# A change to a kernel

A Trainium2 kernel in Tile for eight cores. Each change is traced through the code before it is run; then its result is given, and at the end why.

## The inputs

From the reference program:

~~~python
D_MODEL = 1024
BATCH = 1
SEQ = 256
DEPTH = 2
DEC_BATCH = 1
DEC_SEQ = 1024
PAST_LEN = 512
GRID_W = 64
D_MIX = 2 * D_MODEL
A_INNER = D_MIX // 2
A_HEAD_DIM = 64
A_HEADS = A_INNER // A_HEAD_DIM
A_GROUPS = 4
A_HPG = A_HEADS // A_GROUPS
A_D_STATE = 128
A_GN = A_GROUPS * A_D_STATE
A_CONV = 4
A_CONV_CH = A_INNER + 2 * A_GN
A_CHUNK = 128
A_IN = A_INNER + A_CONV_CH + 2 * A_HEADS
B_CH = D_MIX // 2
B_CONV = 31
B_IN = 3 * B_CH
L0_IN = A_IN + B_IN
L0_OUT = A_INNER + B_CH
C_WIDTH = D_MIX
C_GROUPS = 16
C_GROUP_DIM = C_WIDTH // C_GROUPS
C_CHUNK = 128
L1_IN = 3 * C_WIDTH
ALPHA = (2 * DEPTH) ** 0.25
BETA = (8 * DEPTH) ** -0.25
LN_EPS = 1e-5
RMS_EPS = 1e-5
POS_BASE = 10000.0
kernel_name = "hybrid_ssd_conformer_gmlp_diffusion_step"
_first_inputs = setup_float32
_narrow_inputs = setup_float32
~~~

The reference program's inputs, by name, type and shape, before any split over the cores:

~~~text
x_prompt: bfloat16 [1, 256, 1024]
x_sample: bfloat16 [1, 1024, 1024]
state_ssd_fwd_l0: bfloat16 [1, 16, 64, 128]
state_ssd_bwd_l0: bfloat16 [1, 16, 64, 128]
c: bfloat16 [1, 1024]
c_ctx: bfloat16 [1024]
ada_w_l0: bfloat16 [1024, 3072]
ada_b_l0: bfloat16 [3072]
w_in_l0: bfloat16 [1024, 6176]
a_conv_w_l0: bfloat16 [4, 2048]
a_conv_b_l0: bfloat16 [2048]
a_dt_bias_f_l0: bfloat16 [16]
a_dt_bias_b_l0: bfloat16 [16]
a_log_f_l0: bfloat16 [16]
a_log_b_l0: bfloat16 [16]
a_d_l0: bfloat16 [16]
a_norm_w_l0: bfloat16 [1024]
b_conv_w_l0: bfloat16 [31, 1024]
b_conv_b_l0: bfloat16 [1024]
b_ln_g_l0: bfloat16 [1024]
b_ln_b_l0: bfloat16 [1024]
w_out_l0: bfloat16 [2048, 1024]
ln_g_l0: bfloat16 [1024]
ln_b_l0: bfloat16 [1024]
ada_w_l1: bfloat16 [1024, 3072]
ada_b_l1: bfloat16 [3072]
w_in_l1: bfloat16 [1024, 6144]
c_ln_g_l1: bfloat16 [2048]
c_ln_b_l1: bfloat16 [2048]
c_ws_l1: bfloat16 [16, 128, 128]
c_bs_l1: bfloat16 [16, 128]
w_out_l1: bfloat16 [2048, 1024]
ln_g_l1: bfloat16 [1024]
ln_b_l1: bfloat16 [1024]
~~~

## The kernel

This version passes the check below. Parts that the changes do not touch are left out, as marked.

~~~python
import numpy as np
# ... lines 2 to 7 stand in the diff
OP = mybir.AluOpType
RG = [list(range(8))]
ALPHA = 4.0 ** 0.25
EPS = 1e-5
CORES = ("core_a", "core_b", "hbm")
def input_shard_spec():
    return {
        "ada_w_l0": (None, CORES),
        "ada_w_l1": (None, CORES),
        "ada_b_l0": (CORES,),
        "ada_b_l1": (CORES,),
        "state_ssd_fwd_l0": (None, CORES, None, None),
        "state_ssd_bwd_l0": (None, CORES, None, None),
        "a_dt_bias_f_l0": (CORES,),
# ... lines 22 to 28 left out
def _bf(a):
    import jax.numpy as jnp
    return np.asarray(jnp.asarray(a, dtype=jnp.float32).astype(jnp.bfloat16))
def _consts():
# ... lines 33 to 35 left out
    le = (i[:, None] <= i[None, :])
    ge = (i[:, None] >= i[None, :])
    eye = (i[:, None] == i[None, :])
    masks = np.concatenate([gt, lt, le, ge, eye], axis=1).astype(np.float32)
# ... lines 40 to 50 left out
def kernel(tc, ins, outs):
    nc = tc.nc
    ins = {k: v[:] for k, v in ins.items()}
    outs = [o[:] for o in outs]
    pid = nc.partition_id()
# ... lines 56 to 58 left out
    def after(inst, *prev, sync=True):
        cls = mybir.DependencyClass.Sync if sync else mybir.DependencyClass.NoSync
        for p in prev:
            if p is not None:
                tc.add_manual_dep(inst.ins, p.ins.name, mybir.DependencyInfo(cls, mybir.DependencyReason.DATA), reason="order")
    def W(name, cols, w):
        return ins[name].rearrange("(k p) n -> p k n", p=128)[:, :, cols:cols + w]
    from contextlib import ExitStack
    es = ExitStack()
    with es:
        cp = es.enter_context(tc.sbuf_pool(name="const", bufs=1))
        pp = es.enter_context(tc.psum_pool(name="ps", bufs=1))
        sp = es.enter_context(tc.sbuf_pool(name="small", bufs=2))
        t1 = es.enter_context(tc.sbuf_pool(name="tok", bufs=1))
        wop = es.enter_context(tc.sbuf_pool(name="wo", bufs=1, side="right"))
        def ps(tag="mm", shape=(128, 512), dt=F32, bufs=3):
            return pp.tile(list(shape), dt, name=tag, tag=tag, bufs=bufs)
# ... lines 76 to 82 left out
        adab = [cp.tile([1, 384], BF, name=f"adab{l}") for l in range(2)]
        crow = cp.tile([16, 128], BF, name="crow")
        masks = cp.tile([128, 5, 128], BF, name="masks")
        M_GT, M_LT, M_LE, M_GE, EYE = (masks[:, m, :] for m in range(5))
        pos = ap.tile([80, 2048], BF, name="pos")
        w0 = xp.tile([128, 8, 900], BF, name="w0")
        wsrc = ins["w_in_l0"].rearrange("(k p) n -> p k n", p=128)
        bcol = pid // 2
        offs = [3104 + pid * 128, 4128 + pid * 128, 5152 + pid * 128, 1024 + pid * 128,
                2048 + bcol * 128, 2560 + bcol * 128, pid * 128]
        def load_w0(m, eng):
            eng.dma_start(out=w0[:, :, 128 * m:128 * m + 128], in_=wsrc[:, :, bass.ds(offs[m], 128)])
        xpr = ins["x_prompt"].rearrange("o (c p) n -> p (o c) n", p=128)
        xsa = ins["x_sample"].rearrange("o (c p) n -> p (o c) n", p=128)
        xtg = [ap.tile([128, n, 1024], BF, name=f"xtok{i}") for i, n in enumerate((2, 4, 4))]
        q_ = nc.sync
        q_.dma_start(out=adaw[0][:], in_=ins["ada_w_l0"].rearrange("(k p) n -> p k n", p=128))
        nc.scalar.dma_start(out=crow[0:8, :], in_=ins["c_ctx"].rearrange("(k p) -> k p", p=128))
        nc.scalar.dma_start(out=crow[8:16, :], in_=ins["c"].rearrange("o (k p) -> (o k) p", p=128))
        nc.scalar.dma_start(out=masks[:], in_=masks_d[:, :].rearrange("p (m f) -> p m f", m=5))
        nc.scalar.dma_start(out=adab[0][:], in_=ins["ada_b_l0"].rearrange("(o n) -> o n", o=1))
        q_.dma_start(out=xtg[0][:], in_=xpr)
        load_w0(3, q_)
        ones = cp.tile([128, 128], BF, name="ones")
        nc.vector.memset(ones[:], 1.0)
        vr = cp.tile([128, 128], BF, name="vr")
        nc.vector.memset(vr[:], 0.0)
        wbr = cp.tile([32, 128], BF, name="wbr")
        nc.vector.memset(wbr[:], 0.0)
        hrow = cp.tile([1, 10], BF, name="hrow")
        brow = cp.tile([1, 256], BF, name="brow")
        st_in = l0.tile([128, 2, 128], BF, name="st_in")
        cofs = [pid * 128, 1024 + bcol * 128, 1536 + bcol * 128]
        small = []
        for j, nm in enumerate(("a_dt_bias_f_l0", "a_dt_bias_b_l0", "a_log_f_l0", "a_log_b_l0", "a_d_l0")):
            small.append((hrow[:, 2 * j:2 * j + 2], ins[nm].rearrange("(o n) -> o n", o=1)))
        for j in range(3):
            small.append((vr[32 + 4 * j:36 + 4 * j, :], ins["a_conv_w_l0"][:, bass.ds(cofs[j], 128)]))
            small.append((vr[44 + j:45 + j, :], ins["a_conv_b_l0"][bass.ds(cofs[j], 128)].rearrange("(o n) -> o n", o=1)))
        for j in range(2):
            small.append((brow[:, 128 * j:128 * j + 128], ins["a_conv_b_l0"][bass.ds(cofs[j], 128)].rearrange("(o n) -> o n", o=1)))
        small.append((vr[47:48, :], ins["b_conv_b_l0"].rearrange("(o n) -> o n", o=1)))
        for j, nm in enumerate(("b_ln_g_l0", "b_ln_b_l0", "a_norm_w_l0", "ln_g_l0", "ln_b_l0", "ln_g_l1", "ln_b_l1")):
            small.append((vr[48 + 8 * j:56 + 8 * j, :], ins[nm].rearrange("(k p) -> k p", p=128)))
        small.append((vr[104:120, :], ins["c_ln_g_l1"].rearrange("(k p) -> k p", p=128)))
        for k4 in range(8):
            nj = 4 if k4 < 7 else 3
            small.append((wbr[4 * k4:4 * k4 + 4, 0:32 * nj].rearrange("q (j c) -> q j c", c=32),
                          ins["b_conv_w_l0"][4 * k4:4 * k4 + nj, :].rearrange("j (q c) -> q j c", c=32)))
# ... lines 132 to 160 left out
        o1024 = cp.tile([128, 128], BF, name="o1024")
# ... lines 162 to 164 left out
        zrow = cp.tile([1, 512], BF, name="zrow")
# ... lines 166 to 172 left out
        def adaln(l):
            pa = ps("pcs", (128, 6), bufs=2)
# ... lines 175 to 181 left out
            with tc.collective(replica_groups=RG, stream="s0", shared_outs=[al[:]], sems=1) as cc:
                inc = cc.remote_dma_broadcast_einops(al[:], mine[:], remote_sem=cc.sems[0], repeat="R p f -> S p R f")
                cc.wait_inc(cc.sems[0], inc, acquire=[al[:]])
# ... lines 185 to 191 left out
        def evac(out, in_):
            nev[0] += 1
            if nev[0] % 2:
                return nc.vector.tensor_copy(out, in_)
            return nc.scalar.activation(out, in_, ACT.Copy)
        sh0, sc0, ga0 = ada0
        TB = ((0, 256), (256, 512), (768, 512))
        def xT(gi):
# ... lines 200 to 210 left out
            for k in range(8):
                p = ps()
                nc.tensor.matmul(p[:], pos[:, 128 * k:128 * k + 128], pos[:, 1024 + t0 - 256:1024 + t0 + 256], start=True, stop=True, skip_group_check=True)
                for q in range(n // 128):
                    nc.tensor.matmul(p[:, 128 * q:128 * q + 128], xtg[gi][:, q, 128 * k:128 * k + 128], EYE,
                                     start=False, stop=True, skip_group_check=True)
                if k % 2:
                    nc.vector.tensor_scalar(hT[:, k, t0:t0 + n], p[:], sc0[:, k, 1:2], sh0[:, k, 1:2], OP.mult, OP.add)
                else:
                    nc.scalar.activation(hT[:, k, t0:t0 + n], p[:], ACT.Identity, scale=sc0[:, k, 1:2], bias=sh0[:, k, 1:2])
        xT(0)
        pv = ps("pcs", (128, 160), BF, bufs=2)
        nc.tensor.transpose(pv[:, 0:128], vr[:], EYE)
        nc.tensor.transpose(pv[:, 128:160], wbr[:], EYE[0:32, 0:32])
        vc = cp.tile([128, 160], F32, name="vc")
        nc.vector.tensor_copy(vc[:], pv[:])
        ph = ps("pcs", (128, 10), bufs=2)
        nc.tensor.matmul(ph[:], ones[0:1, :], hrow[:], start=True, stop=True)
        hb = cp.tile([128, 10], F32, name="hb")
        nc.vector.tensor_copy(hb[:], ph[:])
        dga = xp.tile([128, 12, 128], BF, name="dga")
        for k in range(12):
            nc.gpsimd.tensor_scalar(dga[:, k, :], EYE, vc[:, 32 + k:33 + k], None, OP.mult)
        dI = l0.tile([128, 2, 128], BF, name="dI")
        for h in range(2):
            nc.gpsimd.tensor_scalar(dI[:, h, :], EYE, hb[:, 8 + h:9 + h], None, OP.mult)
        q32 = cp.tile([128, 32], BF, name="q32")
        with nc.allow_low_precision("0/1"):
            nc.vector.tensor_reduce(q32[:], EYE.rearrange("p (b t) -> p t b", b=4), mybir.AxisListType.X, OP.add)
        dgb = xp.tile([128, 8, 4, 32], BF, name="dgb")
        wbh = cp.tile([128, 32], BF, name="wbh")
        nc.vector.tensor_scalar(wbh[:], vc[:, 128:160], 0.5, None, OP.mult)
        nc.gpsimd.tensor_tensor(dgb[:].rearrange("p k q c -> p (k q) c"), wbh[:].unsqueeze(2).broadcast_to([128, 32, 32]),
                                q32[:].unsqueeze(1).broadcast_to([128, 32, 32]), OP.mult)
        x0a = t1.tile([128, 8, 160], BF, name="xa", tag="xa", bufs=1)
        def own_tokens():
            for k0 in (0, 4):
                p = ps(shape=(128, 4, 128))
                for k in range(4):
                    cs = slice(128 * (k0 + k), 128 * (k0 + k) + 128)
                    nc.tensor.matmul(p[:, k, :], xo_s[:, cs], EYE, start=True, stop=False)
                    nc.tensor.matmul(p[:, k, :], pos[:, cs], sel_o[:], start=False, stop=True)
                nc.scalar.activation(x0a[:, k0:k0 + 4, 32:160], p[:], ACT.Copy, scale=ALPHA)
            p = ps(shape=(128, 8, 32))
            for k in range(8):
                nc.tensor.matmul(p[:, k, :], xo_p[:, 128 * k:128 * k + 128], EYE[0:32, 0:32], start=True, stop=True)
            nc.scalar.activation(x0a[:, :, 0:32], p[:], ACT.Copy, scale=ALPHA)
        def proj(m, t0, n):
            p = ps()
# ... lines 260 to 272 left out
        pdt = ps("pcs", (128, 10, 4), bufs=2)
# ... lines 274 to 281 left out
        def in_proj(t0, n):
            for j in range(3):
                p = proj(3 + j, t0, n)
                evac(raw[j][:, RO(t0):RO(t0) + n], p[:, 0:n])
            for c in range(t0 // 128, (t0 + n) // 128):
                for k in range(8):
                    nc.tensor.matmul(pdt[:, c, :], hT[:, k, 128 * c:128 * c + 128], w0[:, k, 896:900], start=(k == 0), stop=False)
                nc.tensor.matmul(pdt[:, c, :], ones[0:1, :], hrow[:, 0:4], start=False, stop=True)
        def conv4(t0, n):
            for j in (1, 2):
                p = ps()
# ... lines 293 to 295 left out
                last_silu.append(nc.scalar.activation(bcT[j - 1][:, t0:t0 + n], p[:, 0:n], ACT.Silu, bias=vc[:, 44 + j:45 + j]))
            for cp2 in range(t0 // 256, (t0 + n) // 256):
                p = ps(shape=(128, 2, 256))
                for q in range(2):
                    c = 2 * cp2 + q
                    o = RO(128 * c)
                    for j in range(2):
                        for k in range(4):
                            nc.tensor.matmul(p[:, q, 128 * j:128 * j + 128], raw[j][:, o + k - 2:o + k + 126], dga[:, 4 * j + k, :], start=(k == 0), stop=False)
                        nc.tensor.matmul(p[:, q, 128 * j:128 * j + 128], ones[0:1, :], brow[:, 128 * j:128 * j + 128], start=False, stop=True)
                last_silu.append(nc.scalar.activation(xsB[:, 2 * cp2:2 * cp2 + 2, :], p[:], ACT.Silu))
# ... lines 307 to 315 left out
        after(spl, *last_silu, sync=False)
        aneg = l0.tile([128, 4], F32, name="aneg")
        ae = nc.scalar.activation(aneg[:], hb[:, 4:8], ACT.Exp)
        after(ae, spl, sync=False)
        dta = l0.tile([128, 10, 4], F32, name="dta")
        nc.vector.scalar_tensor_tensor(dta[:], dt[:], -1.0, aneg[:].unsqueeze(1).broadcast_to([128, 10, 4]), OP.mult, OP.mult)
        own_tokens()
        ada1 = adaln(1)
        ada = [ada0, ada1]
        esa.close()
        wo0 = wop.tile([128, 16, 1024], BF, name="wo", tag="wo", bufs=1)
        so0 = ins["w_out_l0"].rearrange("(k p) n -> p k n", p=128)
        so1 = ins["w_out_l1"].rearrange("(k p) n -> p k n", p=128)
        s1 = ins["w_in_l1"].rearrange("(k p) n -> p k n", p=128)
        for q in range(4):
            nc.sync.dma_start(out=wo0[:, 4 * q:4 * q + 4, :], in_=so0[:, 4 * q:4 * q + 4, :])
        for k in range(8):
# ... lines 333 to 338 stand in the diff
        nc.gpsimd.memset(upad[:, 0:16], 0.0)
        nc.gpsimd.memset(upad[:, 272:288], 0.0)
        nc.gpsimd.memset(upad[:, 1312:1332], 0.0)
        gsrc = l0.tile([128, 8, 160], BF, name="gsrc")
        usrc = l0.tile([128, 8, 160], BF, name="usrc")
        uall = l0.tile([128, 8, 160], BF, name="uall")
        gall = l0.tile([128, 8, 160], BF, name="gall")
        sz = l0.tile([128, 1280], BF, name="sz")
        def tanh_of(p, n):
            th = sp.tile([128, 512], BF, name="th")
            after(nc.scalar.activation(th[:, 0:n], p[:, 0:n], ACT.Tanh, scale=0.5), spl, sync=False)
            return th
        def zp(i):
# ... lines 352 to 354 left out
            nc.vector.scalar_tensor_tensor(sz[:, t0:t0 + n], th[:, 0:n], 1.0, p[:, 0:n], OP.add, OP.mult)
        def glu(i):
# ... lines 357 to 359 left out
            nc.vector.scalar_tensor_tensor(upad[:, UO(t0):UO(t0) + n], th[:, 0:n], 1.0, p[:, 0:n], OP.add, OP.mult)
# ... lines 361 to 364 left out
        def conv31(i):
            t0, n = TB[i]
            p = ps()
# ... lines 368 to 371 left out
            nc.scalar.activation(a2a_view(usrc, t0, n), tokv(p[:, 0:n], t0, n), ACT.Identity, bias=vc[:, 47:48])
        def gatep(i):
# ... lines 374 to 376 left out
            nc.vector.scalar_tensor_tensor(a2a_view(gsrc, t0, n), tokv(th[:, 0:n], t0, n), 1.0, tokv(p[:, 0:n], t0, n), OP.add, OP.mult)
        def a2a_u():
            with tc.collective(replica_groups=RG, stream="u", shared_outs=[uall[:], gall[:]], sems=2) as cc:
                for k, (d, s) in enumerate(((uall, usrc), (gall, gsrc))):
                    inc = cc.remote_dma_broadcast_einops(d[:], s[:], remote_sem=cc.sems[k], rearrange="R p S f -> S p R f")
                    cc.wait_inc(cc.sems[k], inc, acquire=[d[:]])
# ... lines 383 to 385 left out
        pst = ps("pcs", (128, 2, 128), BF, bufs=2)
        for d in range(2):
            nc.tensor.transpose(pst[:, d, :], st_in[:, d, :], EYE)
        H, Hb = [None, None], [None, None]
        seen = set()
        def unit(d, c):
            e_col = 127 if d == 0 else 0
            cs = slice(128 * c, 128 * c + 128)
            first, last = {0: (0, 1), 1: (1, 0)}[d], {0: (1, 9), 1: (0, 2)}[d]
            if c == (0, 1)[d]:
                H[d] = Hb[d] = None
            if c == (2, 9)[d]:
                H[d] = S_.tile([128, 128], F32, name="H", tag=f"H{d}")
                nc.vector.tensor_copy(H[d][:], pst[:, d, :])
                Hb[d] = S_.tile([128, 128], BF, name="Hb", tag=f"Hb{d}")
                nc.vector.tensor_copy(Hb[d][:], pst[:, d, :])
            rh = S_.tile([128, 2, 128], BF, name="rh", tag="rh")
            nc.gpsimd.tensor_tensor(rh[:], masks[:, 2 + d, :].unsqueeze(1).broadcast_to([128, 2, 128]),
                                    dta[:, c, 2 * d:2 * d + 2].unsqueeze(2).broadcast_to([128, 2, 128]), OP.mult)
            p = ps("le", (128, 2, 2, 128), bufs=2)
            nc.tensor.matmul(p[:, 0], M_GT if d == 0 else M_LT, rh[:], start=True, stop=True)
            nc.tensor.matmul(p[:, 1], ones[:], rh[:], start=True, stop=True)
            LE = S_.tile([128, 2, 2, 128], BF, name="LE", tag="LE")
            nc.scalar.activation(LE[:], p[:], ACT.Exp)
            pcs = ps("pcs", (128, 2, 128), bufs=2)
            nc.tensor.matmul(pcs[:, 0, :], BT[:, cs], CT[:, cs], start=True, stop=True)
            cbm = S_.tile([128, 128], BF, name="cbm", tag="cbm")
            nc.vector.tensor_tensor(cbm[:], pcs[:, 0, :], masks[:, 2 + d, :], OP.mult)
            M = S_.tile([128, 2, 128], BF, name="M", tag="M")
            nc.vector.tensor_tensor(M[:], LE[:, 0], cbm[:].unsqueeze(1).broadcast_to([128, 2, 128]), OP.mult)
            ce = S_.tile([128, 2, 128], BF, name="ce", tag="ce")
            nc.vector.tensor_tensor(ce[:], LE[:, 1], CT[:, cs].unsqueeze(1).broadcast_to([128, 2, 128]), OP.mult)
            xs_c = xsB[:, c, 0:128].rearrange("p (h f) -> p h f", h=2)
            xd = S_.tile([128, 2, 64], BF, name="xd", tag="xd")
            nc.gpsimd.tensor_tensor(xd[:], xs_c, dt[:, c, 2 * d:2 * d + 2].unsqueeze(2).broadcast_to([128, 2, 64]), OP.mult)
            need_state = not (c == last[1])
            if need_state:
                xdd = S_.tile([128, 2, 64], BF, name="xdd", tag="xdd")
                nc.vector.tensor_tensor(xdd[:], xd[:], LE[:, 0, :, e_col].unsqueeze(2).broadcast_to([128, 2, 64]), OP.mult)
                nc.tensor.matmul(pcs[:, 1, :], xsB[:, c, 128:256], xdd[:].rearrange("p h f -> p (h f)"), start=True, stop=True)
            py = ps("py", (128, 128), bufs=1)
            second = c in seen
            seen.add(c)
            if second:
                nc.tensor.matmul(py[:], EYE, ypart[:, c, :], start=True, stop=True, skip_group_check=True)
            for h in range(2):
                o = py[64 * h:64 * h + 64, :]
                mm = [(xd[:, h, :], M[:, h, :])]
                if d == 0:
                    mm.append((xsB[:, c, 64 * h:64 * h + 64], dI[:, h, :]))
                if Hb[d] is not None:
                    mm.append((Hb[d][:, 64 * h:64 * h + 64], ce[:, h, :]))
                for n_, (a, b) in enumerate(mm):
                    nc.tensor.matmul(o, a, b, start=(n_ == 0 and not second), stop=(n_ == len(mm) - 1), skip_group_check=second)
            if second:
                nc.vector.tensor_tensor(a2a_view(ysrc, 128 * c, 128), tokv(py[:], 128 * c, 128), tokv(sz[:, cs], 128 * c, 128), OP.mult)
            else:
                nc.scalar.activation(ypart[:, c, :], py[:], ACT.Copy)
            if need_state:
                Hn = S_.tile([128, 128], F32, name="H", tag=f"H{d}")
                if H[d] is None:
                    nc.vector.tensor_copy(Hn[:], pcs[:, 1, :])
                else:
                    for h in range(2):
                        hs = slice(64 * h, 64 * h + 64)
                        nc.vector.scalar_tensor_tensor(Hn[:, hs], H[d][:, hs], LE[:, 1, h, e_col:e_col + 1], pcs[:, 1, hs], OP.mult, OP.add)
                if c == last[0]:
                    nc.gpsimd.tensor_copy(hfin[:, d, :], Hn[:])
                else:
                    Hb[d] = S_.tile([128, 128], BF, name="Hb", tag=f"Hb{d}")
                    nc.vector.tensor_copy(Hb[d][:], Hn[:])
                H[d] = Hn
        zp(0)
        for (d, c) in ((0, 0), (1, 1)):
            unit(d, c)
        glu(0)
        glu(1)
        for (d, c) in ((0, 1), (1, 0)):
            unit(d, c)
        glu(2)
        shifts()
        pf = ps("pcs", (128, 2, 128), BF, bufs=2)
        for d in range(2):
# ... lines 469 to 475 stand in the diff
            for fn, i in filler[2 * s_:2 * s_ + 2]:
# ... lines 477 to 482 stand in the diff
            inc = cc.remote_dma_broadcast_einops(yall[:], ysrc[:], remote_sem=cc.sems[0], rearrange="R p S f -> S p R f")
# ... lines 484 to 510 stand in the diff
            nc.vector.tensor_scalar(y[:].bitcast(I32), v.bitcast(I32), -0.5, float(0x5f3759df), OP.mult, OP.add)
            for it in range(3):
                nc.vector.tensor_tensor(a[:], v, y[:], OP.mult)
                nc.vector.scalar_tensor_tensor(a[:], a[:], -0.5, y[:], OP.mult, OP.mult)
                if it < 2:
                    y2 = pool.tile(shp, F32, name="nwy", tag="nwy", bufs=2)
                    nc.vector.scalar_tensor_tensor(y2[:], a[:], 1.5, y[:], OP.add, OP.mult)
# ... lines 518 to 546 stand in the diff
        nc.vector.tensor_scalar(hq[:], vc[:, 48:64], 0.25, None, OP.mult)
        uth = t0p.tile([128, 8, 160], BF, name="uth")
        for b in range(8):
            nc.scalar.activation(uth[:, b, :], ub[:, b, :], ACT.Tanh, scale=hg[:, b:b + 1], bias=hg[:, 8 + b:9 + b])
            nc.vector.tensor_scalar(ub[:, b, :], ub[:, b, :], hq[:, b:b + 1], hq[:, 8 + b:9 + b], OP.mult, OP.add)
# ... lines 552 to 558 stand in the diff
            p = ps("le", (128, 2, 160), bufs=2)
            for q in range(2):
# ... lines 561 to 598 stand in the diff
        sh1, sc1, ga1 = ada[1]
        lng, lnb = vc[:, 72:80], vc[:, 80:88]
        mg = t1.tile([128, 8, 2], F32, name="mg")
        mb = t1.tile([128, 8, 2], F32, name="mb")
        nc.gpsimd.tensor_tensor(mg[:], sc1[:], lng.unsqueeze(2).broadcast_to([128, 8, 2]), OP.mult)
        nc.gpsimd.tensor_tensor(mb[:], sc1[:], lnb.unsqueeze(2).broadcast_to([128, 8, 2]), OP.mult)
# ... lines 605 to 642 stand in the diff
                nc.tensor.matmul(pvp[32 * b:32 * b + 32, :], h1[:, k, 0:32], w1[1][:, k, 512 * b:512 * b + 512], start=(k == 0), stop=(k == 7),
                                 tile_position=(0, 32 * b))
        bst = l1.tile([128, 6], F32, name="bst")
        nc.vector.bn_stats(bst[:], pvp[:])
        mvp = l1.tile([128, 2], F32, name="mvp")
        nc.vector.bn_aggr(mvp[:], bst[:])
        mm2 = l1.tile([128, 2], F32, name="mm2")
        nc.vector.tensor_copy(mm2[:, 0:1], mvp[:, 0:1])
        nc.vector.scalar_tensor_tensor(mm2[:, 1:2], mvp[:, 0:1], mvp[:, 0:1], mvp[:, 1:2], OP.mult, OP.add)
        qs = l1.tile([128, 4, 32], F32, name="qs")
        nc.vector.tensor_scalar(qs[:], q32[:].unsqueeze(1).broadcast_to([128, 4, 32]), 0.25, None, OP.mult)
        pq = ps("pcs", (128, 2), bufs=2)
        nc.tensor.matmul(pq[:], qs[:].rearrange("p b t -> p (b t)"), mm2[:], start=True, stop=True)
        mq = l1.tile([128, 2], F32, name="mq")
        nc.vector.tensor_copy(mq[:], pq[:])
        vq = l1.tile([128, 2], F32, name="vq")
        nc.vector.tensor_tensor(vq[:, 0:1], mq[:, 0:1], mq[:, 0:1], OP.mult)
        nc.vector.tensor_tensor(vq[:, 0:1], mq[:, 1:2], vq[:, 0:1], OP.subtract)
        nc.vector.tensor_scalar(vq[:, 0:1], vq[:, 0:1], 0.0, EPS, OP.max, OP.add)
        rsqrt(vq[:, 1:2], vq[:, 0:1], l1, True)
        vhp = l1.tile([128, 512], BF, name="vhp")
        nc.vector.tensor_scalar(vhp[:], pvp[:], mq[:, 0:1], vq[:, 1:2], OP.subtract, OP.mult)
        vdram = nc.dram_tensor("vprompt", [8 * 128 * 512], BF)
        vd = vdram[:]
        vmine = nc.dram_tensor("vmine", [128 * 512], BF)
        nc.sync.dma_start(out=vmine[:].rearrange("(p f) -> p f", p=128), in_=vhp[:])
# ... lines 669 to 684 stand in the diff
            pvs.append(p)
        mvs = l1.tile([128, 2], F32, name="mvs")
        nc.vector.bn_aggr(mvs[:], bs4[:].rearrange("p b s -> p (b s)"))
        rs_ = l1.tile([128, 2], F32, name="rs_")
        nc.vector.tensor_scalar(rs_[:, 1:2], mvs[:, 1:2], EPS, None, OP.add)
        rsqrt(rs_[:, 0:1], rs_[:, 1:2], l1, True)
        nc.vector.scalar_tensor_tensor(rs_[:, 1:2], mvs[:, 0:1], -1.0, rs_[:, 0:1], OP.mult, OP.mult)
        for b in range(4):
            if b % 2:
                nc.vector.tensor_scalar(vh[:, 512 * b:512 * b + 512], pvs[b][:], mvs[:, 0:1], rs_[:, 0:1], OP.subtract, OP.mult)
            else:
                nc.scalar.activation(vh[:, 512 * b:512 * b + 512], pvs[b][:], ACT.Identity, scale=rs_[:, 0:1], bias=rs_[:, 1:2])
        ug = l1.tile([128, 16, 160], BF, name="ug")
        trip = [(0, 3), (3, 3), (6, 3), (9, 3), (12, 3), (15, 1)]
        for (b0, nb) in trip:
            pg = ps("mm", (128, 3, 160))
            for b in range(nb):
                for k in range(8):
                    nc.tensor.matmul(pg[:, b, :], w1[2][:, k, 128 * (b0 + b):128 * (b0 + b) + 128], h1[:, k, :], start=(k == 0), stop=(k == 7))
            sg = sp.tile([128, 3, 160], BF, name="sg")
            nc.scalar.activation(sg[:, 0:nb, :], pg[:, 0:nb, :], ACT.Silu)
            pu = ps("mm", (128, 3, 160))
            for b in range(nb):
                for k in range(8):
                    nc.tensor.matmul(pu[:, b, :], w1[0][:, k, 128 * (b0 + b):128 * (b0 + b) + 128], h1[:, k, :], start=(k == 0), stop=(k == 7))
            nc.vector.tensor_tensor(ug[:, b0:b0 + nb, :], pu[:, 0:nb, :], sg[:, 0:nb, :], OP.mult)
        ss = l1.tile([128, 16, 160], BF, name="ss")
        for (b0, nb) in trip:
            p = ps("le", (128, 3, 160), bufs=2)
            for b in range(nb):
                gi = b0 + b
                nc.tensor.matmul(p[:, b, 32:160], vh[:, 128 * gi:128 * gi + 128], wT[:, gi, :], start=True, stop=True)
# ... lines 717 to 740 stand in the diff
~~~

## The check

Each version is built for the chip and then run in the instruction-level simulator with its race detector on. The run must end, and the outputs must be finite and agree with the reference within bounds. A version can fail by a data race, a semaphore race, a deadlock, NaN or inf, wrong values, a read of memory that it has not written, or a refusal by the build. The simulator fills memory that was never written with NaN and refuses most reads of bytes that still belong to an earlier tile. Tile gives a tile its slot at its first write; tiles of one tag take their slots in the order in which the code first writes them, while other ready work may be reordered; a deadlock over slots is found when the kernel is built.

## Change 1, to the kernel above

~~~diff
--- before.py
+++ after.py
@@ -2,6 +2,8 @@
 from concourse import mybir
 import concourse.bass as bass
 import concourse.tile as tile
+from concourse.libnrt import PhysicalAddress, logical_to_physical_core_id
+from concourse.replica_groups import get_dma_mask_from_physical
 BF = mybir.dt.bfloat16
 F32 = mybir.dt.float32
 ACT = mybir.ActivationFunctionType
@@ -333,6 +335,31 @@
             nc.vector.tensor_scalar(wo0[:, k, :], wo0[:, k, :], vc[:, 64 + k:65 + k], None, OP.mult)
         esS = ExitStack()
         S_ = esS.enter_context(tc.sbuf_pool(name="ssd", bufs=3, reuse_waits="tile"))
+        ws = S_.tile([128, 16, 128], BF, name="ws", bufs=1)
+        nc.sync.dma_start(out=ws[:], in_=ins["c_ws_l1"].rearrange("g i j -> i g j"))
+        bB = S_.tile([128, 2048], BF, name="bB", bufs=1)
+        nc.sync.dma_start(out=bB[:], in_=ins["c_ln_b_l1"].rearrange("(o n) -> o n", o=1).broadcast_to([128, 2048]))
+        bs = S_.tile([16, 128], BF, name="bs", bufs=1)
+        nc.sync.dma_start(out=bs[:], in_=ins["c_bs_l1"])
+        wT = cp.tile([128, 16, 128], BF, name="wT")
+        sb_ = cp.tile([128, 16, 160], BF, name="sbias")
+        wTp = cp.tile([128, 16, 32], BF, name="wTp")
+        poff = (pid % 4) * 32
+        def spatial_weights():
+            for q in range(2):
+                p = ps("le", (128, 8, 128), BF, bufs=2)
+                for b in range(8):
+                    nc.tensor.transpose(p[:, b, :], ws[:, 8 * q + b, :], EYE)
+                evac(wT[:, 8 * q:8 * q + 8, :], p[:])
+            nc.gpsimd.tensor_copy(wTp[:], wT[:, :, bass.ds(poff, 32)])
+            for q in range(4):
+                p = ps("pcs", (128, 4, 128), bufs=2)
+                for b in range(4):
+                    gi = 4 * q + b
+                    nc.tensor.matmul(p[:, b, :], bB[:, 128 * gi:128 * gi + 128], wT[:, gi, :], start=True, stop=False)
+                    nc.tensor.matmul(p[:, b, :], EYE[0:16, gi:gi + 1].broadcast_to([16, 128]), bs[:], start=False, stop=True)
+                evac(sb_[:, 4 * q:4 * q + 4, 32:160], p[:])
+            nc.gpsimd.tensor_copy(sb_[:, :, 0:32], sb_[:, :, bass.ds(poff + 32, 32)])
         upad = xp.tile([128, 1332], BF, name="upad")
         U4 = xp.tile([128, 4, 1328], BF, name="U4")
         UO = lambda t0: 16 + t0 if t0 < 256 else 288 + t0 - 256
@@ -469,7 +496,7 @@
             nc.tensor.transpose(pf[:, d, :], hfin[:, d, :], EYE)
         hmine = l0.tile([128, 2, 128], BF, name="hmine")
         nc.scalar.activation(hmine[:], pf[:], ACT.Copy)
-        filler = [(zp, 1), (zp, 2), (gatep, 0), (gatep, 1), (gatep, 2), (conv31, 0), (conv31, 1), (conv31, 2)]
+        filler = [(gatep, 0), (gatep, 1), (gatep, 2), (zp, 1), (zp, 2), (conv31, 0), (conv31, 1), (conv31, 2)]
         for s_ in range(8):
             unit(0, 2 + s_)
             unit(1, 9 - s_)
@@ -477,6 +504,7 @@
                 fn(i)
             if s_ == 3:
                 a2a_u()
+        spatial_weights()
         yall = l0.tile([128, 8, 160], BF, name="yall")
         hall = l0.tile([128, 8, 256], BF, name="hall")
         with tc.collective(replica_groups=RG, stream="s2", shared_outs=[yall[:], hall[:]], sems=2) as cc:
@@ -484,27 +512,22 @@
             cc.wait_inc(cc.sems[0], inc, acquire=[yall[:]])
             inc = cc.remote_dma_broadcast_einops(hall[:], hmine[:].rearrange("p d n -> p (d n)"), remote_sem=cc.sems[1], repeat="R p f -> S p R f")
             cc.wait_inc(cc.sems[1], inc, acquire=[hall[:]])
-        for d in range(2):
-            nc.sync.dma_start(out=outs[2 + d].rearrange("o h p n -> (o h p) n").rearrange("(r q) n -> q r n", q=128),
-                              in_=hall[:, :, 128 * d:128 * d + 128])
         esS.close()
         esx.close()
         t0p = es0.enter_context(tc.sbuf_pool(name="t0", bufs=1, reuse_waits="tile"))
         w1p = es.enter_context(tc.sbuf_pool(name="w1v", bufs=1, side="right", reuse_waits="tile"))
         w1 = [None] * 3
-        def load_w1(b, pool):
+        def load_w1(b, pool, behind=None):
             w1[b] = pool.tile([128, 8, 2048], BF, name=f"w1_{b}", tag=f"w1_{b}", bufs=1)
             for k in range(0, 8, 2):
-                nc.sync.dma_start(out=w1[b][:, k:k + 2, :], in_=s1[:, k:k + 2, 2048 * b:2048 * b + 2048])
+                after(nc.sync.dma_start(out=w1[b][:, k:k + 2, :], in_=s1[:, k:k + 2, 2048 * b:2048 * b + 2048]), behind)
         load_w1(1, w1p)
-        def rsqrt(out, v, pool, newton):
+        def rsqrt(out, v, pool, newton=False):
             shp = list(v.shape)
             if not newton:
                 t = pool.tile(shp, F32, name="rq", tag="rq", bufs=1)
-                i = nc.scalar.activation(t[:], v, ACT.Sqrt)
-                with nc.allow_low_precision("bf16 factor"):
-                    nc.vector.reciprocal(out, t[:])
-                return i
+                nc.scalar.activation(t[:], v, ACT.Ln)
+                return nc.scalar.activation(out, t[:], ACT.Exp, scale=-0.5)
             y = pool.tile(shp, F32, name="nwy", tag="nwy", bufs=2)
             a = pool.tile(shp, F32, name="nwa", tag="nwa", bufs=1)
             I32 = mybir.dt.int32
@@ -518,29 +541,29 @@
                     y = y2
                 else:
                     nc.vector.scalar_tensor_tensor(out, a[:], 1.5, y[:], OP.add, OP.mult)
-        def stats(src, sq, pool, newton=False):
-            p = ps("le", (128, 2, 160), bufs=2)
-            for b in range(8):
-                nc.tensor.matmul(p[:, 0, :], o1024[:], src[:, b, :], start=(b == 0), stop=(b == 7))
-            for b in range(8):
-                nc.tensor.matmul(p[:, 1, :], o1024[:], sq[:, b, :], start=(b == 0), stop=(b == 7))
-            mean = pool.tile([128, 160], F32, name="mean", tag="mean", bufs=1)
-            nc.vector.tensor_copy(mean[:], p[:, 0, :])
-            m2 = pool.tile([128, 160], F32, name="m2", tag="m2", bufs=1)
-            nc.vector.tensor_tensor(m2[:], mean[:], mean[:], OP.mult)
+        def rstd_mr(p, n, pool, newton=False):
+            m2 = pool.tile([128, n], F32, name="m2", tag="m2", bufs=1)
+            nc.scalar.activation(m2[:], p[:, 0, :], ACT.Square)
             nc.vector.tensor_tensor(m2[:], p[:, 1, :], m2[:], OP.subtract)
-            rstd = pool.tile([128, 160], BF, name="rstd", tag="rstd", bufs=1)
+            rstd = pool.tile([128, n], BF, name="rstd", tag="rstd", bufs=1)
             nc.vector.tensor_scalar(m2[:], m2[:], 0.0, EPS, OP.max, OP.add)
             rsqrt(rstd[:], m2[:], pool, newton)
-            return mean, rstd
-        def bc8(t):
-            return t[:].unsqueeze(1).broadcast_to([128, 8, 160])
+            mr = pool.tile([128, n], BF, name="mr", tag="mr", bufs=1)
+            nc.vector.tensor_tensor(mr[:], p[:, 0, :], rstd[:], OP.mult)
+            return rstd, mr
+        def bc(t, nb):
+            return t[:].unsqueeze(1).broadcast_to([128, nb, t.shape[-1]])
         usq = t0p.tile([128, 8, 160], BF, name="sq", tag="sq")
         nc.gpsimd.tensor_tensor(usq[:], uall[:], uall[:], OP.mult)
-        mean, rstd = stats(uall, usq, t0p, newton=True)
+        pst = ps("le", (128, 2, 160), bufs=2)
+        for b in range(8):
+            nc.tensor.matmul(pst[:, 0, :], o1024[:], uall[:, b, :], start=(b == 0), stop=(b == 7))
+        for b in range(8):
+            nc.tensor.matmul(pst[:, 1, :], o1024[:], usq[:, b, :], start=(b == 0), stop=(b == 7))
+        rstd, mr = rstd_mr(pst, 160, t0p, newton=True)
         ub = t0p.tile([128, 8, 160], BF, name="ub")
-        nc.vector.tensor_tensor(ub[:], uall[:], bc8(mean), OP.subtract)
-        nc.vector.tensor_tensor(ub[:], ub[:], bc8(rstd), OP.mult)
+        nc.vector.tensor_tensor(ub[:], uall[:], bc(rstd, 8), OP.mult)
+        nc.vector.tensor_tensor(ub[:], ub[:], bc(mr, 8), OP.subtract)
         hg = t0p.tile([128, 16], F32, name="hg")
         nc.vector.tensor_scalar(hg[:], vc[:, 48:64], 0.5, None, OP.mult)
         hq = t0p.tile([128, 16], F32, name="hq")
@@ -552,7 +575,8 @@
         nc.vector.tensor_tensor(ub[:], ub[:], gall[:], OP.mult)
         nc.vector.scalar_tensor_tensor(ub[:], uth[:], 1.0, ub[:], OP.add, OP.mult)
         ysq = t0p.tile([128, 8, 160], BF, name="sq", tag="sq")
-        nc.vector.tensor_tensor(ysq[:], yall[:], yall[:], OP.mult)
+        yfirst = nc.vector.tensor_tensor(ysq[:, 0:4, :], yall[:, 0:4, :], yall[:, 0:4, :], OP.mult)
+        nc.scalar.activation(ysq[:, 4:8, :], yall[:, 4:8, :], ACT.Square)
         yr = t0p.tile([128, 4, 160], BF, name="yr")
         yv = t0p.tile([128, 4, 160], F32, name="yv")
         for gg in range(2):
@@ -561,38 +585,50 @@
                 for b in range(2):
                     nc.tensor.matmul(p[:, q, :], o256[:], ysq[:, 4 * gg + 2 * q + b, :], start=(b == 0), stop=(b == 1))
             nc.vector.tensor_scalar(yv[:, 2 * gg:2 * gg + 2, :], p[:], 4 * EPS, None, OP.add)
-        rsqrt(yr[:], yv[:], t0p, False)
+        rsqrt(yr[:], yv[:], t0p)
         yn = t0p.tile([128, 8, 160], BF, name="yn")
         nc.vector.tensor_tensor(yn[:].rearrange("p (g b) t -> p g b t", g=4), yall[:].rearrange("p (g b) t -> p g b t", g=4),
                                 yr[:].unsqueeze(2).broadcast_to([128, 4, 2, 160]), OP.mult)
-        def out_ln(wo, kin, x_res, gate, pool):
-            groups = ((0, 3), (3, 3), (6, 2))
+        def out_ln(wo, kin, x_res, gate, pool, c0, n, groups, tags, newton=False):
             accs = []
             for gi, (b0, nb) in enumerate(groups):
-                p = pp.tile([128, 3, 160], F32, name="acc", tag="mm", bufs=3)
-                nc.tensor.matmul(p[:, 0:nb, :], zrow[:, 0:128], zrow[:, 0:160 * nb], start=True, stop=True, skip_group_check=True)
+                p = pp.tile([128, nb, n], F32, name="acc", tag=tags[gi][0], bufs=tags[gi][1])
+                nc.tensor.matmul(p[:], zrow[:, 0:128], zrow[:, 0:n * nb], start=True, stop=True, skip_group_check=True)
                 accs.append((p, b0, nb))
-            for ki, (kt, kk, wk) in enumerate(kin):
-                for (p, b0, nb) in accs:
+            r = pool.tile([128, 8, n], BF, name="r", tag="r", bufs=2)
+            sq = pool.tile([128, 8, n], BF, name="sq", tag="sq", bufs=1)
+            pst = ps("le", (128, 2, n), bufs=2)
+            nc.tensor.matmul(pst[:], zrow[:, 0:128], zrow[:, 0:2 * n], start=True, stop=True, skip_group_check=True)
+            h = len(kin) // 2
+            for (p, b0, nb), ks in [(a, kin[0:h]) for a in accs] + [(a, kin[h:]) for a in accs]:
+                last = ks[-1] is kin[-1]
+                for i, (kt, kk, wk) in enumerate(ks):
                     for b in range(nb):
-                        nc.tensor.matmul(p[:, b, :], wo[:, wk, 128 * (b0 + b):128 * (b0 + b) + 128], kt[:, kk, :],
-                                         start=False, stop=(ki == len(kin) - 1), skip_group_check=True)
-            r = pool.tile([128, 8, 160], BF, name="r", tag="r", bufs=1)
-            for (p, b0, nb) in accs:
+                        nc.tensor.matmul(p[:, b, :], wo[:, wk, 128 * (b0 + b):128 * (b0 + b) + 128], kt[:, kk, c0:c0 + n],
+                                         start=False, stop=(last and i == len(ks) - 1), skip_group_check=True)
+                if not last:
+                    continue
                 for b in range(nb):
                     for (a, z, cnd) in ((0, 32, 0), (32, 160, 1)):
-                        nc.vector.scalar_tensor_tensor(r[:, b0 + b, a:z], p[:, b, a:z], gate[:, b0 + b, cnd:cnd + 1], x_res[:, b0 + b, a:z], OP.mult, OP.add)
-            sq = pool.tile([128, 8, 160], BF, name="sq", tag="sq", bufs=1)
-            nc.vector.tensor_tensor(sq[:], r[:], r[:], OP.mult)
-            mean, rstd = stats(r, sq, pool)
-            nc.vector.tensor_tensor(r[:], r[:], bc8(mean), OP.subtract)
-            nc.vector.tensor_tensor(r[:], r[:], bc8(rstd), OP.mult)
-            return r
-        xh = out_ln(wo0, [(ub, k, 8 + k) for k in range(8)] + [(yn, k, k) for k in range(8)], x0a, ga0, t1)
+                        a, z = max(a, c0), min(z, c0 + n)
+                        if a < z:
+                            nc.vector.scalar_tensor_tensor(r[:, b0 + b, a - c0:z - c0], p[:, b, a - c0:z - c0], gate[:, b0 + b, cnd:cnd + 1],
+                                                           x_res[:, b0 + b, a:z], OP.mult, OP.add)
+                nc.scalar.activation(sq[:, b0:b0 + nb, :], r[:, b0:b0 + nb, :], ACT.Square)
+                for b in range(b0, b0 + nb):
+                    nc.tensor.matmul(pst[:, 0, :], o1024[:], r[:, b, :], start=False, stop=(b == 7), skip_group_check=True)
+                for b in range(b0, b0 + nb):
+                    nc.tensor.matmul(pst[:, 1, :], o1024[:], sq[:, b, :], start=False, stop=(b == 7), skip_group_check=True)
+            return (r, *rstd_mr(pst, n, pool, newton))
+        G3 = ((0, 3), (3, 3), (6, 2))
+        xh, rstd, mr = out_ln(wo0, [(ub, k, 8 + k) for k in range(8)] + [(yn, k, k) for k in range(8)], x0a, ga0, t1, 0, 160, G3, [("mm", 3)] * 3)
         es0.close()
         w1q = es.enter_context(tc.sbuf_pool(name="w1q", bufs=1, side="right", reuse_waits="tile"))
-        load_w1(2, w1q)
-        load_w1(0, w1q)
+        load_w1(2, w1q, yfirst)
+        load_w1(0, w1q, yfirst)
+        for d in range(2):
+            nc.scalar.dma_start(out=outs[2 + d].rearrange("o h p n -> (o h p) n").rearrange("(r q) n -> q r n", q=128),
+                                in_=hall[:, :, 128 * d:128 * d + 128])
         wo1 = wop.tile([128, 16, 1024], BF, name="wo", tag="wo", bufs=1)
         for q in range(4):
             nc.sync.dma_start(out=wo1[:, 4 * q:4 * q + 4, :], in_=so1[:, 4 * q:4 * q + 4, :])
@@ -605,38 +641,18 @@
         nc.gpsimd.tensor_tensor(mb[:], mb[:], sh1, OP.add)
         h1 = t1.tile([128, 8, 160], BF, name="h1")
         x1a = t1.tile([128, 8, 160], BF, name="xa", tag="xa", bufs=1)
-        for k in range(8):
-            for (a, z, cnd) in ((0, 32, 0), (32, 160, 1)):
-                nc.vector.tensor_scalar(h1[:, k, a:z], xh[:, k, a:z], mg[:, k, cnd:cnd + 1], mb[:, k, cnd:cnd + 1], OP.mult, OP.add)
+        for k0 in range(0, 8, 2):
+            ks = slice(k0, k0 + 2)
+            nc.vector.tensor_tensor(xh[:, ks, :], xh[:, ks, :], bc(rstd, 2), OP.mult)
+            nc.vector.tensor_tensor(xh[:, ks, :], xh[:, ks, :], bc(mr, 2), OP.subtract)
+            for k in (k0, k0 + 1):
+                for (a, z, cnd) in ((0, 32, 0), (32, 160, 1)):
+                    nc.vector.tensor_scalar(h1[:, k, a:z], xh[:, k, a:z], mg[:, k, cnd:cnd + 1], mb[:, k, cnd:cnd + 1], OP.mult, OP.add)
         lnga = t1.tile([128, 16], F32, name="lnga")
         nc.gpsimd.tensor_scalar(lnga[:], vc[:, 72:88], ALPHA, None, OP.mult)
         for k in range(8):
             nc.gpsimd.tensor_scalar(x1a[:, k, :], xh[:, k, :], lnga[:, k:k + 1], lnga[:, 8 + k:9 + k], OP.mult, OP.add)
         l1 = es.enter_context(tc.sbuf_pool(name="l1", bufs=1, reuse_waits="tile"))
-        ws = l1.tile([128, 16, 128], BF, name="ws", tag="a")
-        nc.scalar.dma_start(out=ws[:], in_=ins["c_ws_l1"].rearrange("g i j -> i g j"))
-        bB = l1.tile([128, 2048], BF, name="bB", tag="b")
-        nc.scalar.dma_start(out=bB[:], in_=ins["c_ln_b_l1"].rearrange("(o n) -> o n", o=1).broadcast_to([128, 2048]))
-        bs = l1.tile([1, 2048], BF, name="bs")
-        nc.scalar.dma_start(out=bs[:], in_=ins["c_bs_l1"].rearrange("g i -> (g i)").rearrange("(o n) -> o n", o=1))
-        wT = l1.tile([128, 16, 128], BF, name="wT")
-        for q in range(2):
-            p = ps("le", (128, 8, 128), BF, bufs=2)
-            for b in range(8):
-                nc.tensor.transpose(p[:, b, :], ws[:, 8 * q + b, :], EYE)
-            evac(wT[:, 8 * q:8 * q + 8, :], p[:])
-        sb_ = l1.tile([128, 16, 160], BF, name="sbias")
-        wTp = l1.tile([128, 16, 32], BF, name="wTp")
-        poff = (pid % 4) * 32
-        nc.gpsimd.tensor_copy(wTp[:], wT[:, :, bass.ds(poff, 32)])
-        for q in range(4):
-            p = ps("pcs", (128, 4, 128), bufs=2)
-            for b in range(4):
-                gi = 4 * q + b
-                nc.tensor.matmul(p[:, b, :], bB[:, 128 * gi:128 * gi + 128], wT[:, gi, :], start=True, stop=False)
-                nc.tensor.matmul(p[:, b, :], ones[0:1, :], bs[:, 128 * gi:128 * gi + 128], start=False, stop=True)
-            evac(sb_[:, 4 * q:4 * q + 4, 32:160], p[:])
-        nc.gpsimd.tensor_copy(sb_[:, :, 0:32], sb_[:, :, bass.ds(poff + 32, 32)])
         pvp = ps("py", (128, 512), bufs=1)
         for k in range(8):
             for b in range(4):
@@ -669,16 +685,16 @@
         with tc.collective(replica_groups=RG, stream="s3", shared_outs=[vd], sems=1) as cc:
             inc = cc.remote_dma_broadcast_einops(vd, vmine[:], remote_sem=cc.sems[0], repeat="R c -> S (R c)")
             cc.wait_inc(cc.sems[0], inc, acquire=[vd])
-        vp = l1.tile([128, 4, 512], BF, name="vp", tag="b")
+        vp = l1.tile([128, 4, 512], BF, name="vp")
         vview = vd.rearrange("(c r b t f) -> c r t b f", c=2, r=4, b=4, t=32)
         cidx = pid // 4
         for q in range(4):
             nc.sync.dma_start(out=vp[32 * q:32 * q + 32, :, :], in_=vview[bass.ds(cidx, 1), q].squeeze(0) if False else vview[bass.ds(cidx, 1), q].rearrange("c t b f -> (c t) b f"))
-        vh = l1.tile([128, 2048], BF, name="vh", tag="a")
+        vh = l1.tile([128, 2048], BF, name="vh")
         pvs = []
         bs4 = l1.tile([128, 4, 6], F32, name="bs4")
         for b in range(4):
-            p = ps() if b < 3 else ps("pcs", bufs=2)
+            p = ps("le" if b < 2 else "pcs", bufs=2)
             for k in range(8):
                 nc.tensor.matmul(p[:], h1[:, k, 32:160], w1[1][:, k, 512 * b:512 * b + 512], start=(k == 0), stop=(k == 7))
             nc.vector.bn_stats(bs4[:, b, :], p[:])
@@ -717,24 +733,37 @@
                 nc.tensor.matmul(p[:, b, 0:32], vp[:, gi // 4, 128 * (gi % 4):128 * (gi % 4) + 128], wTp[:, gi, :], start=True, stop=True)
                 nc.vector.scalar_tensor_tensor(ss[:, gi, :], p[:, b, :], vc[:, 104 + gi:105 + gi], sb_[:, gi, :], OP.mult, OP.add)
             nc.vector.tensor_tensor(ug[:, b0:b0 + nb, :], ug[:, b0:b0 + nb, :], ss[:, b0:b0 + nb, :], OP.mult)
-        xf = out_ln(wo1, [(ug, k, k) for k in range(16)], x1a, ga1, t1)
-        xo = l1.tile([128, 8, 160], BF, name="xo")
-        for k in range(8):
-            nc.vector.tensor_scalar(xo[:, k, :], xf[:, k, :], vc[:, 88 + k:89 + k], vc[:, 96 + k:97 + k], OP.mult, OP.add)
-        pts = ps("le", (128, 8, 128), BF, bufs=2)
-        ptp = ps("le", (128, 8, 128), BF, bufs=2)
-        for k in range(8):
-            nc.tensor.transpose(pts[:, k, :], xo[:, k, 32:160], EYE)
-            nc.tensor.transpose(ptp[0:32, k, :], xo[:, k, 0:32], EYE)
-        fs = l1.tile([128, 1024], BF, name="fs")
-        fp = l1.tile([32, 1024], BF, name="fp")
-        nc.vector.tensor_copy(fs[:], pts[:].rearrange("p k f -> p (k f)"))
-        nc.scalar.activation(fp[:], ptp[0:32].rearrange("p k f -> p (k f)"), ACT.Copy)
-        fsa = w1p.tile([128, 8, 1024], BF, name="fsa", tag="w1_1", bufs=1)
+        fsa = w1p.tile([64, 8, 1024], BF, name="fsa", tag="w1_1", bufs=1)
         fpa = w1q.tile([32, 8, 1024], BF, name="fpa", tag="w1_2", bufs=1)
-        with tc.collective(replica_groups=RG, stream="s0", shared_outs=[fsa[:], fpa[:]], sems=2) as cc:
-            for k, (d, s) in enumerate(((fpa, fp), (fsa, fs))):
-                inc = cc.remote_dma_broadcast_einops(d[:], s[:], remote_sem=cc.sems[k], repeat="R p f -> S p R f")
-                cc.wait_inc(cc.sems[k], inc, acquire=[d[:]])
-        nc.sync.dma_start(out=outs[0].rearrange("o (r p) f -> p (o r) f", r=8), in_=fpa[:])
-        nc.scalar.dma_start(out=outs[1].rearrange("o (r p) f -> p (o r) f", r=8), in_=fsa[:])
+        def finish(c0, n, dsts, tags, stream):
+            xf, rstd, mr = out_ln(wo1, [(ug, k, k) for k in range(16)], x1a, ga1, t1, c0, n, ((0, 4), (4, 4)), tags)
+            nc.vector.tensor_tensor(xf[:], xf[:], bc(rstd, 8), OP.mult)
+            nc.vector.tensor_tensor(xf[:], xf[:], bc(mr, 8), OP.subtract)
+            for k in range(8):
+                nc.vector.tensor_scalar(xf[:, k, :], xf[:, k, :], vc[:, 88 + k:89 + k], vc[:, 96 + k:97 + k], OP.mult, OP.add)
+            srcs = []
+            for i, (d, a, z, w) in enumerate(dsts):
+                pt = ps("py" if i else "le", (128, 8, 128), BF, bufs=1 if i else 2)
+                for k in range(8):
+                    nc.tensor.transpose(pt[0:z - a, k, :], xf[:, k, a - c0:z - c0], EYE)
+                f = l1.tile([z - a, 1024], BF, name="f")
+                if i:
+                    nc.scalar.activation(f[:], pt[0:z - a].rearrange("p k f -> p (k f)"), ACT.Copy)
+                else:
+                    nc.vector.tensor_copy(f[:], pt[0:z - a].rearrange("p k f -> p (k f)"))
+                srcs.append(f)
+            with tc.collective(replica_groups=RG, stream=stream, shared_outs=[d[:] for (d, *_) in dsts], sems=len(dsts)) as cc:
+                for arm in tc.SwitchCoreId([mybir.EngineType.Pool], n=128):
+                    rank = arm.logical % 8
+                    tgt = PhysicalAddress.from_phys(logical_to_physical_core_id(arm.logical - rank, arm.node_id_4, trn_type="TRN2"), node_id=arm.node_id_4)
+                    mask = get_dma_mask_from_physical(arm.pa.phys, tgt.phys)
+                    for k, ((d, a, z, w), f) in enumerate(zip(dsts, srcs)):
+                        cc.remote_dma(d[:, rank, :], f[:], remote_sem=cc.sems[k], pid=tgt.pnc, routing_id=tgt.rid, dma_engine_mask=mask)
+                for k, (d, a, z, w) in enumerate(dsts):
+                    cc.wait_inc(cc.sems[k], 8 * bin(mask).count("1"), acquire=[d[:]])
+            for k, (d, a, z, w) in enumerate(dsts):
+                nc.sync.dma_start(out=w, in_=d[:])
+        o1 = outs[1].rearrange("o (r p) f -> p (o r) f", r=8)
+        fsb = w1q.tile([64, 8, 1024], BF, name="fsb", tag="w1_0", bufs=1)
+        finish(0, 96, [(fpa, 0, 32, outs[0].rearrange("o (r p) f -> p (o r) f", r=8)), (fsa, 32, 96, o1[0:64])], [("mm", 3)] * 2, "f0")
+        finish(96, 64, [(fsb, 96, 160, o1[64:128])], [("mm", 3), ("pcs", 2)], "f1")
~~~

### Trace

1. The hunks in order.
- Imports: `PhysicalAddress`, `logical_to_physical_core_id` and `get_dma_mask_from_physical`.
- `ws`, `bB` and `bs` move into `S_` with `bufs=1`. `wT`, `sb_` and `wTp` move into `cp`. `spatial_weights` uses PSUM tags `le` and `pcs`, two slots each.
- The filler order puts `gatep` before `zp`; `spatial_weights()` runs after the eight unit pairs.
- The `outs[2+d]` DMAs move later and to the scalar queue. `load_w1` takes an extra dependency. The non-Newton `rsqrt` becomes Ln then Exp.
- `stats` becomes `rstd_mr`; `ysq` is split over two engines.
- `out_ln` takes a column range and tags; `r` has `bufs=2`, `sq` has `bufs=1`.
- `h1` is normalised in pairs of blocks. `vp` and `vh` lose their shared tags. `pvs` uses `le` and `pcs`.
- The tail becomes `finish`, called for 96 and then 64 columns. It uses `fsa`, `fpa`, `fsb`, an `l1` tile `f`, and `cc.remote_dma` inside `SwitchCoreId`.

2. Spatial weights. Is the new bias matmul right? `EYE[0:16, gi:gi+1].broadcast_to([16, 128])` is a 16x128 stationary operand whose only nonzero row is `gi`, and `bs` is 16x128. By `lhsT.T @ rhs`, every output row is `bs[gi, :]`, which is what the removed ones-row product gave. For q=0, b=0, gi=0; for the last trip, q=3, b=3, gi=15, still inside 16 rows. A `[128,4,128]` fp32 tile is 2048 bytes, one bank; a bf16 `[128,8,128]` tile is also 2048 bytes. `sb_[:, :, 0:32]` is read from columns `poff+32` up to at most 160, written by the four `evac` calls before it.

3. Space. `cp` gains 4096+5120+1024 = 10240 bytes, and `S_` gains 4096+4096+256 = 8448 bytes. Many allocations are in omitted lines, so the total cannot be formed.

4. Filler. `zp(1)` moves from s_=0 to s_=1, and `zp(2)` from s_=0 to s_=2. Does a second visit read `sz` too early? The directions meet when 2+s_ has been covered by the other one: at s_=4, `unit(0,6)` revisits chunk 6, which `unit(1,6)` visited at s_=3. The first second visit is therefore at s_=4, after both `zp` calls. `gatep(2)` is at s_=1 and `conv31(2)` at s_=3, so `a2a_u()` at s_=3 still follows every writer of `gsrc` and `usrc`.

5. Statistics. `rstd_mr` reads `p[:, 0, :]` as the mean and forms `m2 = E[x^2] - mean^2`; then x*rstd - mean*rstd equals the old (x - mean)*rstd. Ln and then Exp with scale -0.5 gives v^-0.5, and v is at least EPS. Each VectorE instruction here has one PSUM tensor operand.

6. `out_ln` accumulation. Two sums share the `pst` bank. The `start=True` zero matmul over `pst[:]` covers 2*160 = 320 fp32 columns, 1280 bytes, and sets the bits of all of them; every later matmul has `start=False`. The Trainium skill's PSUM page says that a matmul without `first_mm` adds where the bit is set, so the interleaved sums do not erase each other. For `finish`, 4*96 = 384 columns and 2*96 = 192 columns fit one bank each. In `finish(0, 96, ...)` the residual ranges are 0:32 and 32:96; in `finish(96, 64, ...)` the first becomes 96:32 and is skipped by `if a < z`, and the second is 96:160.

7. `pvs` holds two `le` and two `pcs` tiles. Each set fits its two slots, and the `vh` lines read all four before the next `le` tile, in the `ss` loop. `pq` is read into `mq` before these. This closes.

8. The moved state output reads `hall`, an `l0` tile, after `es0.close()`. Which stack holds `l0` is in left-out lines, so nothing is concluded from it.

9. Tile `f`. The first `finish` has two destinations.
- i=0: `fpa`, a=0, z=32, `f` is `[32, 1024]`, 2048 bytes per partition.
- i=1: `fsa`, a=32, z=96, `f` is `[64, 1024]`, also 2048 bytes.

Both come from `l1.tile([z - a, 1024], BF, name="f")`, with no tag and no `bufs`. `l1` is opened with `bufs=1`. The default tag is the name, so both tiles share tag `f` and one slot. The removed code used two names, `fs` and `fp`.

10. Can the first `f` be released before the second is written? Its readers are the `cc.remote_dma(d[:, rank, :], f[:], ...)` calls with k=0. Those come after the loop, since `srcs.append(f)` keeps both tiles until `zip(dsts, srcs)`. The second tile's first write is `nc.scalar.activation(f[:], ...)` at i=1, which needs the slot and so waits for the k=0 send. Could the k=0 send be moved ahead of that write? It sits in a `SwitchCoreId` arm, where k=0 and k=1 are issued together, and k=1 reads the second `f`. A conditional block is scheduled as one unit, so the block waits for the second `f`, which waits for the slot, which waits for the block. The cycle is independent of timing.

11. The second `finish` has one destination and one `f`, and adds no further cycle by itself. `fsb` takes the `w1_0` slot after the last `pu` matmul, and `fpa` takes `w1_2` after the last `pg` matmul; both precede `finish` in the code.

12. The semaphore count. All eight ranks send to `arm.logical - rank`, rank 0 of the group, while the `cc.wait_inc(cc.sems[k], 8 * bin(mask).count("1"), ...)` lines stand outside the arms. Do ranks 1 to 7 wait for increments that none of the printed sends gives them? No printed line limits the wait to rank 0, though how the collective scope handles it is not shown. This stays open and would also be a hang.

13. Weighing. The arithmetic, bank use and filler order hold. The single slot of tag `f` needs two simultaneously live tiles, with a cycle certain on every schedule and met at scheduling, before any simulation. The forecast is that the build will report a deadlock over the slot of `f` in the first `finish`; the open wait of step 12 ranks behind it.

Verdict before the run: it deadlocks (chance of passing: 7 in 100).

### Result

The version deadlocked.

~~~text
concourse.bass_interp.DeadlockException: Deadlock detected!
Tile f_2912 (needed by I-2913, InstActivation from kernel.py::751) is waiting for a slot of tag 'f' (without tag= or offset=, a tile's tag is its name) of pool 'l1' (bufs=1); all of that tag's slots are held by f_2901.
If the tiles on a line above must be live at the same time, raise bufs= for their tag or give some of them another tag.
Core 0, ins I-2917, BassTileSwitchBlock from kernel.py::756 deadlocked waiting for instruction I-2913, InstActivation from kernel.py::751 to complete in instruction I-2917
Core 0, ins I-3174, InstRemoteWaitInc from kernel.py::763 deadlocked waiting for instruction I-2961, InstRemoteDMAHostgenTriggerAnt from kernel.py::761 to start in instruction I-3174
Core 0, ins I-3174, InstRemoteWaitInc from kernel.py::763 deadlocked waiting for instruction I-3087, InstRemoteDMAHostgenTriggerAnt from kernel.py::761 to start in instruction I-3174
Core 0, ins I-3174, InstRemoteWaitInc from kernel.py::763 deadlocked waiting for instruction I-3075, InstRemoteDMAHostgenTriggerAnt from kernel.py:
~~~

## Trying a fix

Steps 9 and 10 found it: f_2912 (I-2913, line 751) awaits f_2901's slot, and switch I-2917 awaits I-2913. With both sends in one switch block, a repair needs two slots. Step 12's hole also needs closing: ranks 1 to 7 announce counts nobody sends, yet write outputs. The message is cut.

~~~diff
--- before.py
+++ after.py
@@ -747,5 +747,5 @@
                 for k in range(8):
                     nc.tensor.transpose(pt[0:z - a, k, :], xf[:, k, a - c0:z - c0], EYE)
-                f = l1.tile([z - a, 1024], BF, name="f")
+                f = l1.tile([z - a, 1024], BF, name="f", tag="f", bufs=2)
                 if i:
                     nc.scalar.activation(f[:], pt[0:z - a].rearrange("p k f -> p (k f)"), ACT.Copy)
@@ -754,12 +754,7 @@
                 srcs.append(f)
             with tc.collective(replica_groups=RG, stream=stream, shared_outs=[d[:] for (d, *_) in dsts], sems=len(dsts)) as cc:
-                for arm in tc.SwitchCoreId([mybir.EngineType.Pool], n=128):
-                    rank = arm.logical % 8
-                    tgt = PhysicalAddress.from_phys(logical_to_physical_core_id(arm.logical - rank, arm.node_id_4, trn_type="TRN2"), node_id=arm.node_id_4)
-                    mask = get_dma_mask_from_physical(arm.pa.phys, tgt.phys)
-                    for k, ((d, a, z, w), f) in enumerate(zip(dsts, srcs)):
-                        cc.remote_dma(d[:, rank, :], f[:], remote_sem=cc.sems[k], pid=tgt.pnc, routing_id=tgt.rid, dma_engine_mask=mask)
-                for k, (d, a, z, w) in enumerate(dsts):
-                    cc.wait_inc(cc.sems[k], 8 * bin(mask).count("1"), acquire=[d[:]])
+                for k, ((d, a, z, w), f) in enumerate(zip(dsts, srcs)):
+                    inc = cc.remote_dma_broadcast_einops(d[:], f[:], remote_sem=cc.sems[k], repeat="R p f -> S p R f")
+                    cc.wait_inc(cc.sems[k], inc, acquire=[d[:]])
             for k, (d, a, z, w) in enumerate(dsts):
                 nc.sync.dma_start(out=w, in_=d[:])
~~~

Two slots hold both sources of the first finish, and the second finish reuses one after its send has read it. The broadcast, in the form the removed tail used, gives every core all eight slices and exactly the count it announces, so its output DMAs read written data. The split into 96 and 64 columns stays. The second slot costs 2048 bytes in l1; the space total, left-out lines and the moved hall read remain the risks. Chance of passing: 70 in 100.

The patched version passed the check.

The run confirms that two slots for `f`, with the broadcasts, pass the check; the patched version was not run on a chip. The patch cures the slot fault. The broadcast part closes step 12's hang by the rule on announced counts, but no run tested it alone. It gives up the change's sends to rank 0 only, while the 96 and 64 column split stays.

## Why change 1 failed

The rule comes from the tool's message: without `tag=` or `offset=`, a tile's tag is its name, and `bufs=1` gives that tag one slot. The removed tail was protected by two names, `fs` and `fp`.

A second fault rests on another rule: every announced count is awaited at the kernel's end, and the output DMAs read the acquired buffers. The removed tail's broadcasts sent to every core what its waits announced.

On a chip. The build stops while the instructions are being ordered, so no program exists and nothing reaches a chip.

On a chip. The build stops while the instructions are being ordered, so no program exists and nothing reaches a chip.

The trace in hindsight. The forecast was right, by the true cause; steps 9 and 10 decided it.

Step 4 is false in "The first second visit is therefore at s_=4". The first are `unit(0, 1)` and `unit(1, 0)`, before the loop; they are safe because `zp(0)` precedes them. Within the loop s_=4 is right. Step 5's "Each VectorE instruction here has one PSUM tensor operand" should say at most one: the `tensor_scalar` on `m2` has none. Nothing rests on it.

Step 12's doubt is not settled by a run of its own, but it is a real second hang: all sends go to rank 0, and ranks 1 to 7 await counts as well. The removed total was doubtful for rank 0 too: `mask` kept the last arm's value after the loop, and nothing printed shows that all eight senders' masks have equally many bits. Steps 3 and 8 stopped at left-out lines without guessing.

To carry over. When a tile is allocated inside a loop and all copies are collected for one later block, count the copies live at once against `bufs` for the tag, which defaults to the name. Check this above all where distinctly named tiles were merged into one loop. When a broadcast is narrowed to one receiver, check that no other core still announces the count or reads the destination.
